# A change to a kernel

A Trainium2 kernel in Tile. Each change is traced through the code before it is run; then its result is given, and at the end why.

## The inputs

From the reference program:

~~~python
D_MODEL = 1024
BATCH = 1
SEQ = 1024
DEPTH = 1
HEAD_DIM = 64
A_HEADS = 8
A_Q_RANK = 256
A_V_LATENT = 128
IDX_HEADS = 8
IDX_DIM = 64
B_HEADS = 8
D_FF = 2816
MAX_TOPK = 256
Q_BLOCK = 128
ROPE_THETA = 10000.0
EPS = 1e-6
A_WIDTH = A_HEADS * HEAD_DIM
B_WIDTH = B_HEADS * HEAD_DIM
IN_SPLITS = (A_Q_RANK, HEAD_DIM, A_V_LATENT, IDX_DIM, IDX_HEADS,
             B_WIDTH, B_WIDTH, B_WIDTH, D_MODEL, D_MODEL)
IN_COLS = sum(IN_SPLITS)
kernel_name = 'hybrid_dsa_stickbreak_macaron'
_drawn_inputs = setup_inputs
def setup_inputs(seed: int = 0) -> dict:
    key = jax.random.key(seed)
    ks = jax.random.split(key, 24)
    f32 = jnp.float32
    def w(k, shape, fan_in):
        return jax.random.normal(k, shape, f32) * (fan_in ** -0.5)
    def gain(k, shape):
        return 1.0 + 0.02 * jax.random.normal(k, shape, f32)
    L = DEPTH
    return {
        'x': jax.random.normal(ks[0], (BATCH, SEQ, D_MODEL), f32),
        'positions': jnp.broadcast_to(jnp.arange(SEQ, dtype=jnp.int32), (BATCH, SEQ)),
        'g_ffn1': gain(ks[1], (L, D_MODEL)),
        'w1_gate': w(ks[2], (L, D_MODEL, D_FF), D_MODEL),
        'w1_up': w(ks[3], (L, D_MODEL, D_FF), D_MODEL),
        'w1_down': w(ks[4], (L, D_FF, D_MODEL), D_FF),
        'g_mix': gain(ks[5], (L, D_MODEL)),
        'w_in': w(ks[6], (L, D_MODEL, IN_COLS), D_MODEL),
        'g_cq': gain(ks[7], (L, A_Q_RANK)),
        'w_uq_a': w(ks[8], (L, A_Q_RANK, A_WIDTH), A_Q_RANK),
        'w_q_idx': w(ks[9], (L, A_Q_RANK, IDX_HEADS * IDX_DIM), A_Q_RANK),
        'g_q_a': gain(ks[10], (L, HEAD_DIM)),
        'g_k_a': gain(ks[11], (L, HEAD_DIM)),
        'w_uv_a': w(ks[12], (L, A_HEADS, A_V_LATENT, HEAD_DIM), A_V_LATENT),
        'w_o_a': w(ks[13], (L, A_WIDTH, D_MODEL), A_WIDTH),
        'w_o_b': w(ks[14], (L, B_WIDTH, D_MODEL), B_WIDTH),
        'w_out': w(ks[15], (L, D_MODEL, D_MODEL), D_MODEL),
        'g_ffn2': gain(ks[16], (L, D_MODEL)),
        'w2_gate': w(ks[17], (L, D_MODEL, D_FF), D_MODEL),
        'w2_up': w(ks[18], (L, D_MODEL, D_FF), D_MODEL),
        'w2_down': w(ks[19], (L, D_FF, D_MODEL), D_FF),
    }
def setup_inputs(seed=0):
    import zlib
    import numpy as np
    out = dict(_drawn_inputs(seed))
    spreads = {}
    factors = {'g_ffn1': 5.455, 'g_mix': 5.095, 'g_cq': 8.0, 'g_q_a': 8.0, 'g_k_a': 8.0, 'g_ffn2': 7.616}
    for name, (base, spread) in spreads.items():
        noise = np.random.default_rng([zlib.crc32(name.encode()), seed]).standard_normal(out[name].shape)
        drawn = base * np.exp(spread * noise) if base else spread * noise
        out[name] = __import__('jax').numpy.asarray(drawn.astype(out[name].dtype))
    for name, factor in factors.items():
        out[name] = (out[name] * factor).astype(out[name].dtype)
    return out
~~~

## The kernel

This version passes the check below. Parts that the changes do not touch are left out, as marked.

~~~python
from contextlib import ExitStack
from collections import defaultdict
from math import prod
import random
import concourse.bass as bass
import concourse.tile as tile
from concourse import mybir
from concourse._compat import with_exitstack
from concourse.masks import make_identity
F32 = mybir.dt.float32
F32R = mybir.dt.float32r
I32 = mybir.dt.int32
# ... lines 13 to 19 left out
PSUM = bass.MemoryType.PSUM
DRAM = bass.MemoryType.DRAM
PE, DVE, ACT, POOL, SP = "PE", "DVE", "Activation", "Pool", "SP"
P = 128
S = 1024
D = 1024
NT = S // P
ND = D // P
DFF = 2816
NF = DFF // P
H = 8
HD = 64
QR = 256
# ... lines 33 to 38 left out
C_CQ, C_KA, C_QB, C_KB, C_VB, C_GA, C_GB = 0, 256, 520, 1032, 1544, 2056, 3080
# ... lines 40 to 57 left out
    def __init__(self, weave, tiles, tag, bufs, shape=(P, 512), dt=F32):
        self.weave, self.tiles, self.tag, self.bufs, self.shape, self.dt, self.live = weave, tiles, tag, bufs, list(shape), dt, []
# ... lines 60 to 67 left out
        w.held[t.tensor.name] = holds
        self.live = (self.live + [t])[-self.bufs:]
# ... lines 70 to 73 left out
class Weave:
    HOP = 0.15
    def __init__(self, nc):
# ... lines 77 to 79 left out
        self.by, self.held, self.marks = {}, defaultdict(int), {}
        self.streams, self.own, self.last = [], None, 0.0
# ... lines 82 to 104 left out
        by = self.by.get(name)
        return 0.0 if by == eng else 0.35 if by == PE else self.HOP
    def flush(self):
        traced = self.nc.cur_bb.bb.instructions
        for i in traced[self.seen:]:
            eng = str(i.engine).split(".")[-1]
# ... lines 111 to 123 left out
            else:
# ... lines 125 to 132 left out
                if not any(a.space == PSUM for a in outs + ins) and (max(a.free_size() for a in outs + ins) > H or eng == DVE and len(reads) > 1):
                    pace = 0.5 if len(reads) < 2 else 0.1
                    if eng == POOL:
                        self.shared = self.shared[-3:] + [(t, t + cost)]
                        self.free[DVE] += (1 - pace) * min(cost, max(self.sbuf - t, 0.0))
                    if eng == DVE:
                        for a, z in self.shared:
                            cost += max(min((z - max(a, t)), (t + cost - max(a, t)) / pace), 0.0) * (1 - pace)
                        self.sbuf = t + cost
                t += cost
                self.free[eng] = self.last = t
# ... lines 144 to 170 left out
        return t
    def spawn(self, gen, rank=1, own=None):
        s = Stream(gen, rank, own or self.own)
        self.streams.append(s)
        self.step(s)
        return s
    def step(self, s):
        own, self.own = self.own, s.own
        try:
            s.need = next(s.gen)
            if not isinstance(s.need, tuple):
                s.need = s.need,
        except StopIteration:
            self.flush()
            s.end = self.last + self.HOP
            self.streams.remove(s)
        self.own = own
    def run(self, own):
        while any(s.own == own for s in self.streams):
            self.flush()
            best = None
            for s in self.streams:
                eng, *needs = s.need
                ready = max(self.when(needs, eng), s.since)
                if ready < float("inf"):
                    rank = next((n for n in needs if isinstance(n, int)), s.rank if eng == PE else min(s.rank, 1))
                    slack = next((n for n in needs if isinstance(n, float)), 0.0)
                    key = max(ready, self.free[eng] if eng != SP else 0.0), rank, ready + slack
                    if best is None or key < best[0]:
                        best = key, s
            assert best, [(s.gen.__name__, s.need) for s in self.streams]
            best[1].since = best[0][0]
            self.step(best[1])
@with_exitstack
def trunk(ctx, tc, x, positions, g_ffn1, w1_gate, w1_up, w1_down, g_mix, w_in, g_cq, w_uq_a, w_q_idx,
          g_q_a, g_k_a, w_uv_a, w_o_a, w_o_b, w_out, g_ffn2, w2_gate, w2_up, w2_down, inv_freq, out):
    nc = tc.nc
    cst = ctx.enter_context(tc.tile_pool(name="cst", bufs=1))
    small = ctx.enter_context(tc.tile_pool(name="small", bufs=4))
    dram = ctx.enter_context(tc.tile_pool(name="dram", bufs=1, space=DRAM))
    ctx.enter_context(tc.tile_pool(name="edge", bufs=1, side="right")).tile([P, 8], F32, name="edger")
    outer = ctx.enter_context(tc.tile_pool(name="outer", bufs=1, side="right"))
    def rawt(name):
        return outer.tile([P, 1024], F32, tag="raw", name=name, bufs=2)
    def wt(name):
        return outer.tile([P, 1024], F32R, tag="w", name=name, bufs=4)
    hpool = []
    def ht(name, dt=F32R):
        return hpool[-1].tile([P, 1024], dt, tag="h", name=name, bufs=16)
    def sm(name, n=1, dt=F32, bufs=4):
        return small.tile([P, n], dt, name=name, bufs=bufs)
    cst.tile([P, 24], F32, name="edgel")
    ident = cst.tile([P, P], F32, name="ident")
    make_identity(nc, ident)
    cst.tile([P, 16], F32, name="pad")
    mhalf = cst.tile([P, H], F32, name="mhalf")
    nc.vector.memset(mhalf, -0.5)
    def column(g, n, name):
        t = cst.tile([P, n], F32, name=name)
        nc.sync.dma_start(t, g[0].rearrange("(k p) -> p k", p=P))
        return t
    def rsqrt(ss, n, dim):
        ms = sm("ms", n)
        nc.vector.tensor_scalar(ms, ss, 1.0 / dim, EPS, op0=ALU.mult, op1=ALU.add)
# ... lines 235 to 244 stand in the diff
        nc.gpsimd.tensor_tensor(wl[:, 0:n], raw[:, 0:n], f32(wh[:, 0:n]), op=ALU.subtract)
        return wh, wl
    def kview(k, n):
        return lambda raw: (raw[:, 0:k * n].rearrange("p (k f) -> p k f", k=k), k * n)
    def wcols(w, c0, n, k0, k, nm, **kw):
        return split(w[0, k0 * P:(k0 + k) * P, c0:c0 + n].rearrange("(k p) f -> p k f", p=P), nm, kview(k, n), **kw)
    def mm3(ps, ah, al, bh, bl, first, last):
        nc.tensor.matmul(ps, ah, bh, start=first, stop=False)
        nc.tensor.matmul(ps, ah, bl, start=False, stop=False)
        nc.tensor.matmul(ps, al, bh, start=False, stop=last)
    def chunks(nk):
        first = 512 if nk - 512 >= 256 or nk <= 512 else nk - 256
        return [(c0, min(first, nk) if not c0 else nk - first) for c0 in range(0, nk, first)]
    def in_turn(*sources):
        order = [f for n in range(max(n for f, n in sources)) for f, m in sources if n < m]
        at = [0]
        def tile_(name):
            at[0] += 1
            return order[(at[0] - 1) % len(order)](name)
        return tile_
    def banks(psum, first=None):
        at = [0]
        def bank(name, letter=None):
            if letter is None:
                letter = "abcd"[at[0] % 4]
                at[0] += 1
            return (first if first and letter == "a" else psum).tile([P, 512], F32, tag=letter, name=name, bufs=2)
        return bank
    def normed(xs, nm, place):
        xn = []
        for t, xt in enumerate(xs):
            xnt = place(f"{nm}xn{t}")
            ss = sm("ss")
            nc.scalar.activation(xnt, xt, AF.Square, accum_out=ss)
            rs = rsqrt(ss, 1, D)
            nc.vector.tensor_scalar(xnt, xt, rs, None, op0=ALU.mult)
            xn.append(xnt)
        return xn
    def turned(xn, k, bank):
        ps = bank("pst")
        for j in range(4):
            nc.tensor.transpose(ps[:, j * P:(j + 1) * P], xn[j][:, k * P:(k + 1) * P], ident)
        return ps
    def turned_half(xn, gcol, bank, half, hi, lo, ks=range(ND)):
        cols = slice(half * 512, half * 512 + 512)
        for k in ks:
            ps = turned(xn, k, bank)
            nc.scalar.activation(hi[k][:, cols], ps, AF.Copy, scale=gcol[:, k:k + 1])
            nc.vector.scalar_tensor_tensor(lo[k][:, cols], ps, gcol[:, k:k + 1], f32(hi[k][:, cols]),
                                           op0=ALU.mult, op1=ALU.subtract)
    def parts(nm):
        return [ht(f"{nm}hi{k}") for k in range(ND)], [ht(f"{nm}lo{k}") for k in range(ND)]
    FACTORS = {1: ("A11", "B11"), 2: ("A12", "B21"), 3: ("S4", "B22"), 4: ("A22", "T4"),
               5: ("S1", "T1"), 6: ("S2", "T2"), 7: ("S3", "T3")}
    HI, LO = slice(0, 512), slice(512, 1024)
    def halve(t, src, eng=None):
        nc.scalar.activation(t[:, HI], src, AF.Copy)
        (eng or nc.gpsimd).tensor_tensor(t[:, LO], src, f32(t[:, HI]), op=ALU.subtract)
        return t
    class Right:
        ROWS = {"B11": (0, 0), "B21": (0, 1), "B12": (1, 0), "B22": (1, 1)}
        def __init__(self, g, bank, gains, yt, ct, tt, ts, spare, nm):
            self.g, self.bank, self.gains, self.yt, self.ct = g, bank, gains, yt, ct
            self.tt, self.ts, self.spare, self.nm = tt, ts, spare, nm
# ... lines 309 to 312 left out
        def gain(self, first=0):
            rows = self.gains(f"{self.nm}g")[0:ND, 0:P]
            nc.sync.dma_start(rows, self.g[0].rearrange("(k p) -> k p", p=P))
# ... lines 316 to 318 left out
            nc.tensor.transpose(ps, rows, ident[0:ND, 0:ND])
# ... lines 320 to 331 left out
        def norm(self, t):
            xt = self.x[t]
            for c, out_ in ((slice(0, 1024), xt),) if self.half else ((HI, self.y[0, 0][t]), (LO, self.y[0, 1][t])):
# ... lines 335 to 338 left out
        def turn(self, n, letters="abcd", less=None, between=0, also=None):
            if n not in self.B:
                self.operands(n)
            rows, out = self.y[self.ROWS[n]], []
            for k in range(4):
                ps = self.bank("pst", letters[k % len(letters)])
                for j in range(4):
                    nc.tensor.transpose(ps[:, j * P:(j + 1) * P], rows[j][:, k * P:(k + 1) * P], ident)
# ... lines 347 to 351 left out
                self.keep([(t[:, HI], ps)])
                self.less([t[:, LO]], [ps], [f32(t[:, HI])])
# ... lines 354 to 371 left out
        def kept(self):
            both = [f32(self.ts(f"{self.nm}raw{k}")) for k in range(4)]
            self.raw = {"T1": [t[:, LO] for t in both], "T3": [t[:, HI] for t in both]}
        def kept2(self):
            self.raw["T4"] = [self.ct(f"{self.nm}r21{k}") for k in range(4)]
        def low(self, n, eng):
            if n not in self.B:
                self.operands(n)
            for t, r in zip(self.B[n], self.raw[n]):
                nc.scalar.activation(t[:, HI], r, AF.Copy)
            for t, r in zip(self.B[n], self.raw[n]):
                eng.tensor_tensor(t[:, LO], r, f32(t[:, HI]), op=ALU.subtract)
    def loader(raw, nm):
        def load(w, f, name):
# ... lines 386 to 389 left out
        return load
    def ffn_in(nm, R, wg, wu, raw, op, sums, ct, bank, staged, rows, first=None, beside=lambda n, ins: None):
        B, load = R.B, loader(raw, nm)
        def left_sides(rs, name, pinned, early=False):
            A11, A12, A21, A22 = (r[:, q] for r in rs for q in (HI, LO))
            O = {n: op(f"{name}{n}") for n in ("A11", "S2", "S3", "S1", "A12", "A22", "S4")}
            s1, s2, s3, s4 = (sums(f"{name}s{n}") for n in range(1, 5))
            in_turn_ = tc.keep_in_program_order if pinned else lambda i: i
            if early:
                halve(O["A11"], A11)
            def rest():
# ... lines 401 to 404 left out
                for n, src in (("A11", A11), ("S2", s2), ("S3", s3), ("S1", s1), ("A12", A12), ("A22", A22), ("S4", s4))[early:]:
                    halve(O[n], src)
                return O
            return rest if early else rest()
        def times(a, b, ps, start=True):
            for k in range(4):
                c, l = slice(k * P, (k + 1) * P), slice(512 + k * P, 512 + (k + 1) * P)
                nc.tensor.matmul(ps, a[:, c], b[k][:, HI], start=start and k == 0, stop=False, skip_group_check=True)
                nc.tensor.matmul(ps, a[:, c], b[k][:, LO], start=False, stop=False, skip_group_check=True)
                ins = nc.tensor.matmul(ps, a[:, l], b[k][:, HI], start=False, stop=k == 3, skip_group_check=True)
            return ins
        def mul(O, n, ps, start=True):
            a, b = FACTORS[n]
            beside("1675243".index(str(n)), times(O[a], B[b], ps, start))
        def products(O, name, nxt):
# ... lines 420 to 432 left out
            tc.keep_in_program_order(nc.vector.tensor_add(u3, u3, pd))
# ... lines 434 to 441 left out
        def opening(raws, rows, nxt):
            A = [dict(zip(("A11", "A12", "A21", "A22"), (r[:, q] for r in rs for q in (HI, LO)))) for rs in raws]
# ... lines 444 to 473 left out
            for t, n in enumerate((("A11",), ("A12",), (), ())):
                R.keep(copies[1 + 2 * t:3 + 2 * t], nc.vector)
                if 4 - t <= len(rows):
                    R.stat(rows[t + len(rows) - 4])
# ... lines 478 to 480 left out
            S = {n: sums(f"{nm}s{n}") for n in ("S1", "S2", "S3", "S4")}
            A11, A12, A21, A22 = (A[1][n] for n in ("A11", "A12", "A21", "A22"))
            nc.vector.tensor_add(S["S1"], A21, A22)
            nc.vector.tensor_sub(S["S2"], S["S1"], A11)
            A[1].update(S)
            for t in rows:
# ... lines 487 to 501 left out
            nc.gpsimd.tensor_sub(S["S3"], A11, A21)
            nc.gpsimd.tensor_sub(S["S4"], A12, S["S2"])
            left(1, "S3")
            R.less(r["T2"], R.turn("B22", "bcdc"), r["T1"])
            R.low("T1", nc.gpsimd)
            half(0, 1, 0, "d")
            half(1, 1, 0, "b")
            R.low("T2", nc.vector)
            left(1, "S4", "A22")
            half(0, 1, 1)
            gate(0, 1)
            half(1, 1, 1)
            gate(1, 1)
            R.less(r["T3"], r["T2"], r["T3"])
            pb = bank("pb", "b")
            up(6, pb)
            R.low("T3", nc.vector)
            nc.vector.tensor_add(u2, u2, pb)
            nxt = nxt()
            pd = bank("pd", "d")
            up(5, pd)
            u3 = ct(f"{nm}u3")
            nc.vector.tensor_add(u3, u2, pd)
            R.less(r["T4"], r["T4"], r["T2"])
            pc = bank("pc", "c")
            up(7, pc)
            R.low("T4", nc.vector)
            nc.vector.tensor_mul(sg[0, 0], sg[0, 0], pa)
            nc.vector.tensor_add(u3, u3, pc)
            nxt = nxt()
            up(3, pd, False)
            c12 = ct(f"{nm}c12")
            nc.vector.tensor_add(c12, u2, pd)
            up(4, pc, False)
            nc.vector.tensor_add(u2, u2, pc)
            return [sg[0, 0], sg[0, 1], sg[1, 0], sg[1, 1]], (None, c12, u2, u3), nxt
        def silu(c):
            sg = ct(f"{nm}sg")
            nc.scalar.activation(sg, c[0], AF.Silu)
            for t in c[1:]:
                nc.scalar.activation(t, t, AF.Silu)
            return sg, *c[1:]
        def finish(p, H, S):
            (a11, a21, a12, a22), (s1, s2, s3) = H, S
            nc.vector.tensor_add(s1, a21, a22)
            nc.vector.tensor_sub(s2, s1, a11)
            nc.vector.tensor_sub(s3, a11, a21)
            nc.vector.tensor_sub(a21, a12, s2)
            for n, t in enumerate((a11, a12, a22, s1, s2, s3, a21)):
                nc.sync.dma_start(staged[p][n * P:(n + 1) * P, :], t)
        def lefts(p, e, pinned=False, early=False):
            if p == NF // 2:
                return None
            return left_sides([load((wg, wu)[e], 2 * p + q, f"{nm}{e}r{p}") for q in range(2)], f"{nm}{e}{p}", pinned, early)
        for p in range(NF // 2):
            if not p:
                first = first or [[load(w, q, f"{nm}{e}r0") for q in range(2)] for e, w in enumerate((wg, wu))]
                with tc.manual_schedule(engines={e.engine for e in (nc.tensor, nc.vector, nc.scalar, nc.gpsimd)}):
                    H, u, nxt = opening(first, rows, lambda: lefts(1, 0, early=True))
            else:
                for e, w in enumerate((wg, wu)):
                    u, nxt = products(nxt, f"{nm}{e}", lambda: lefts(p + e, 1 - e, True))
                    if not e:
                        H = silu(u)
            for a, b in zip(H, u):
                if b is not None:
# ... lines 568 to 573 stand in the diff
            src = sums(f"{nm}{n}{p}r")
            nc.sync.dma_start(src, staged[p][STAGED[n] * P:(STAGED[n] + 1) * P, :])
            return halve(op(f"{nm}{n}{p}"), src, eng)
        def rows(f, c=slice(0, 1024)):
            return wd[0, f * P:(f + 1) * P, c]
        def wraw(parts, name):
            t = raw(name)
            at = 0
            for src in parts:
                n = src.shape[-1]
                nc.sync.dma_start(t[:, at:at + n], src)
                at += n
            return t
        def feed(n, p):
            V = nc.vector
            if n == 0:
                w1, w2 = wraw([rows(2 * p)], f"{nm}w1"), wraw([rows(2 * p + 1)], f"{nm}w2")
                t2, t4 = op(f"{nm}T2"), op(f"{nm}T4")
                a, b = sums(f"{nm}t2"), sums(f"{nm}t4")
                V.tensor_sub(a, w1[:, Bl], w1[:, A])
                V.tensor_sub(a, w2[:, Bl], a)
                V.tensor_sub(b, w2[:, A], a)
                return (left("S2", p), halve(t2, a, V)), (left("A22", p, V), halve(t4, b, V))
            if n == 1:
                w1 = wraw([rows(2 * p)], f"{nm}w1")
                t1, b11 = op(f"{nm}T1"), op(f"{nm}B11")
                a = sums(f"{nm}t1")
                V.tensor_sub(a, w1[:, Bl], w1[:, A])
                return (left("S1", p), halve(t1, a, V)), (left("A11", p, V), halve(b11, w1[:, A], V))
            if n == 2:
                w1 = wraw([rows(2 * p, Bl), rows(2 * p + 1, Bl)], f"{nm}w1")
                t3, b22 = op(f"{nm}T3"), op(f"{nm}B22")
                a = sums(f"{nm}t3")
                V.tensor_sub(a, w1[:, Bl], w1[:, A])
                return (left("S3", p), halve(t3, a, V)), (left("S4", p, V), halve(b22, w1[:, Bl], V))
            src = sums(f"{nm}b21")
            nc.sync.dma_start(src, rows(2 * p + 1, A))
            return (left("A12", p), halve(op(f"{nm}B21"), src, V)),
        def onto(x_, ps):
            nc.vector.scalar_tensor_tensor(x_, ps, 0.5, x_, op0=ALU.mult, op1=ALU.add)
        def add(x_, t):
            return lambda: nc.vector.tensor_add(x_, x_, t)
        u2, later = [], []
        for n, ps_ in enumerate(((6, 4), (5, 1), (7, 3), (2,))):
            ps = [[bank(f"p{q}", "abcd"[m]) for m in range(4)] for q in ps_]
            last = NF // 2 - 1
            for p in range(NF // 2):
                for q, (S, T) in enumerate(feed(n, p)):
                    for m in range(4):
# ... lines 623 to 629 stand in the diff
                after(n, p)
            half = []
            for m in range(4):
                x11, x12, x21, x22 = (xs[t][:, c] for t in (m, m + 4) for c in (A, Bl))
                if n < 3:
                    s_ = aux(f"{nm}half{n}")
                    nc.scalar.activation(s_, ps[0][m], AF.Copy, scale=0.5)
                    half.append(s_)
                if n == 0:
                    onto(x21, ps[1][m])
                elif n == 1:
                    onto(u2[m], ps[1][m])
                    onto(x11, ps[1][m])
                    later += [add(x21, u2[m]), add(u2[m], s_), add(x12, u2[m]), add(x22, u2[m])]
                elif n == 2:
                    onto(x12, ps[1][m])
                    later += [add(x21, s_), add(x22, s_)]
                else:
                    onto(x11, ps[0][m])
            u2 = u2 or half
            after(n, None)
    def due(n, p):
        return {(0, 4): 4, (0, 5): 5, (0, 6): 6, (0, 7): 7, (1, 0): 0, (1, 1): 1, (1, 2): 2, (1, 3): 3}.get((n, p))
    xd, x2d = (dram.tile([S, D], F32, name=n) for n in ("xd", "x2d"))
    staged = [[dram.tile([7 * P, 512], F32, name=f"staged{n}{p}") for p in range(NF // 2)] for n in range(2)]
    qkd = {nm: dram.tile([512, S], F32, name=f"{nm}d") for nm in ("qh", "ql", "kh", "kl")}
    vd = dram.tile([S + 1, 512], F32, name="vd")
    gd = dram.tile([2 * D, S], F32, name="gd")
    qad = dram.tile([S, D], F32, name="qad")
    kad = [dram.tile([P, S], F32, name=f"ka{p}d") for p in "hl"]
    vad = [dram.tile([P, S], F32, name=f"va{p}d") for p in "hl"]
    vhd = dram.tile([S, 2 * H * HD], F32, name="vhd")
    ybd = [dram.tile([512, S], F32, name=f"yb{p}d") for p in "hl"]
    obd, md = dram.tile([D, S], F32, name="obd"), dram.tile([D, 512], F32, name="md")
    roped, ropeqd = (dram.tile([P, 1024], F32, name=n) for n in ("roped", "ropeqd"))
    cqd = [dram.tile([P, 1024], F32, name=f"cqd{n}") for n in range(2)]
    bd = dram.tile([P, 4224], BF16, name="bd")
    columns = {f"wg{g}": C_GA + g * P for g in (*range(ND, 2 * ND), *range(ND))}
    columns.update((f"wqk{base}{pr}", base + pr * P) for pr in range(4) for base in (C_QB, C_KB))
    split_of = {nm: [dram.tile([P, 1024], F32, name=f"{nm}{part}d") for part in "hl"] for nm in columns}
    rows_of = w_in[0].rearrange("(k p) f -> p k f", p=P)
    put_high, put_low = nc.scalar.dma_start, nc.gpsimd.dma_start
    def latents_of(W, t, ps, ks=range(ND)):
        m = slice(t * P, (t + 1) * P)
        for k in ks:
            wh, wl = (w[:, (k % 4) * QR:(k % 4 + 1) * QR] for w in W[k // 4])
            mm3(ps, h2h[k][:, m], h2l[k][:, m], wh, wl, k == 0, k == ND - 1)
    def latents_normed(c, ps):
        ss = sm("ss")
        nc.scalar.activation(c, ps, AF.Square, accum_out=ss)
        rs = rsqrt(ss, 1, QR)
        nc.vector.tensor_scalar(c, ps, rs, None, op0=ALU.mult)
    def ring(pool):
        op = in_turn((wt, 4), (lambda name: pool.tile([P, 1024], F32R, tag="r", name=name, bufs=NR), NR))
        raw = in_turn((rawt, 2), (lambda name: pool.tile([P, 1024], F32, tag="raw", name=name, bufs=2), 2))
        return op, raw
    def of(pool, tag, bufs, n=1024, dt=F32):
        return lambda name: pool.tile([P, n], dt, tag=tag, name=name, bufs=bufs)
    NR, NC_ = 5, 12
    ctx1, ctxf = ExitStack(), ExitStack()
    fpsum = ctxf.enter_context(tc.tile_pool(name="psf", bufs=1, space=PSUM))
    with tc.tile_pool(name="ring1", bufs=1) as rpool, tc.tile_pool(name="s1", bufs=1) as spool, tc.tile_pool(name="ps1", bufs=1, space=PSUM) as psum:
        op, raw = ring(rpool)
        bank = banks(psum, fpsum)
        sums, pair = of(spool, "s", 5, 512), of(spool, "pair", 2, 512, F32R)
        with tc.tile_pool(name="t1", bufs=1, side="right") as tpool, tc.tile_pool(name="c1", bufs=1) as cpool:
# ... lines 696 to 700 left out
            R = Right(g_ffn1, bank, fp(op), fp(in_turn((c5, 5), (c3, 3))), early, tt, ts, fp(in_turn((pair, 2), (ct, 2))), "a")
# ... lines 702 to 705 left out
            for k, n in enumerate(splits):
                agenda[n].append("split")
                agenda[n + 1].append("store")
                agenda[splits[k - 4] + 3 if k > 3 else k].append("load")
            def behind(ins, *others):
                for o in others:
                    tc.add_manual_dep(o.ins, ins.ins.name, mybir.DependencyInfo(
                        mybir.DependencyClass.Sync, mybir.DependencyReason.DATA), reason="pace")
            def beside(n, ins):
                at, turn[0] = turn[0], turn[0] + 1
                for step in agenda.pop(at, ()):
                    if step == "load":
# ... lines 718 to 720 left out
                        behind(ins, nc.sync.dma_start(raw.rearrange("p (k f) -> p k f", f=P),
                                                      rows_of[:, c // P:(c + 512) // P, columns[nm]:columns[nm] + P]))
                    elif step == "split":
                        nm, c, raw = held.pop(0)
                        hi = late("swh")
                        behind(ins, nc.scalar.activation(hi, raw, AF.Copy))
                        nc.vector.tensor_tensor(raw, raw, f32(hi), op=ALU.subtract)
                        halved.append((nm, c, raw, hi))
                    else:
                        nm, c, raw, hi = halved.pop(0)
                        behind(ins, *(nc.sync.dma_start(d[:, c:c + 512], part)
                                      for d, part in zip(split_of[nm], (f32(hi), raw))))
            def rows(t):
                xs.append(fp(tt if t > 3 else ts)(f"x{t}"))
                nc.sync.dma_start(xs[t], x[0, t * P:(t + 1) * P, :])
            load = loader(raw, "a")
            for t in range(4):
                rows(t)
                if t == 1:
                    R.gain(20)
            first = [[load(w, q, f"a{e}r0") for q in range(2)] for e, w in enumerate((w1_gate, w1_up))]
            for t in range(4, NT):
                rows(t)
            gcolm = column(g_mix, ND, "gcolm")
            gcolq = column(g_cq, QR // P, "gcolq")
            R.place(xs[0:4], 0)
            R.stat(0)
            for t in range(4):
                if t < 3:
                    R.stat(t + 1)
                R.norm(t)
            R.second = lambda: R.place(xs[4:8], 1, sums)
            ffn_in("a", R, w1_gate, w1_up, raw, op, sums, ct, bank, staged[0], range(4), first, beside)
            assert not agenda and not held and not halved and not pieces
        hpool.append(tc.tile_pool(name="hpool", bufs=1, side="right"))
        hstack = ExitStack()
        hpool[0] = hstack.enter_context(hpool[0])
        pool = ctx1.enter_context(tc.tile_pool(name="x1", bufs=1))
        lat = of(ctx1.enter_context(tc.tile_pool(name="lat", bufs=1, side="right")), "c", 4, 512)
        sx = of(pool, "n", 4)
        def rope_tables():
            rope = sx("rope")
            cos2 = rope[:, 0:512].rearrange("p (t d) -> p t d", t=NT)
            sin2 = rope[:, 512:1024].rearrange("p (t d) -> p t d", t=NT)
            ropeq = sx("ropeq")
            qcos = ropeq[:, 0:512].rearrange("p (t d) -> p t d", t=NT)
            qsin = ropeq[:, 512:1024].rearrange("p (t d) -> p t d", t=NT)
            posi = cst.tile([P, NT], I32, name="posi")
            nc.sync.dma_start(posi, positions[0].rearrange("(t p) -> p t", p=P))
            posf = cst.tile([P, NT], F32, name="posf")
            tc.keep_in_program_order(nc.vector.tensor_copy(posf, posi))
            freq = pool.tile([P, 32], F32, name="freq")
            nc.sync.dma_start(freq, inv_freq.partition_broadcast(P))
            gq = pool.tile([P, HD], F32, name="gq")
            nc.sync.dma_start(gq, g_q_a[0].partition_broadcast(P))
            tmp = sx("ropet")
            ang, n_, nh, nl = (tmp[:, j * 256:(j + 1) * 256] for j in range(4))
            a3 = lambda a: a.rearrange("p (t d) -> p t d", t=NT)
            nc.vector.tensor_mul(a3(ang), bc(posf, 2, 32), bc(freq, 1, NT))
            MAG = 12582912.0
            nc.vector.tensor_scalar(n_, ang, 1.0 / TWO_PI, MAG, op0=ALU.mult, op1=ALU.add)
            nc.vector.tensor_scalar(n_, n_, -MAG, None, op0=ALU.add)
            nc.vector.tensor_scalar(nh, n_, 1.0 / 2048, MAG, op0=ALU.mult, op1=ALU.add)
            nc.vector.tensor_scalar(nh, nh, -MAG, 2048.0, op0=ALU.add, op1=ALU.mult)
            nc.vector.tensor_sub(nl, n_, nh)
            for c in _pieces(TWO_PI, (10, 23, 36)):
                for part in (nh, nl):
                    nc.vector.scalar_tensor_tensor(ang, part, -c, ang, op0=ALU.mult, op1=ALU.add)
            def wrap(a, m):
                nc.vector.tensor_scalar(m, a, PI, -TWO_PI, op0=ALU.is_gt, op1=ALU.mult)
                nc.vector.tensor_add(a, a, m)
                nc.vector.tensor_scalar(m, a, -PI, TWO_PI, op0=ALU.is_lt, op1=ALU.mult)
                nc.vector.tensor_add(a, a, m)
            P32 = 3.1415925
            wrap(ang, n_)
            nc.vector.tensor_scalar(nh, ang, PI / 2, None, op0=ALU.add)
            wrap(nh, n_)
            for a in (ang, nh):
                nc.vector.tensor_scalar(a, a, P32, -P32, op0=ALU.min, op1=ALU.max)
            nc.scalar.activation(sin2[:, :, 32:64], a3(ang), AF.Sin)
            nc.vector.tensor_scalar(sin2[:, :, 0:32], sin2[:, :, 32:64], -1.0, None, op0=ALU.mult)
            nc.scalar.activation(cos2[:, :, 0:32], a3(nh), AF.Sin)
            nc.vector.tensor_copy(cos2[:, :, 32:64], cos2[:, :, 0:32])
            tc.keep_in_program_order(nc.vector.tensor_scalar(gq, gq, HD ** -0.5, None, op0=ALU.mult))
            nc.vector.tensor_mul(qcos, cos2, bc(gq, 1, NT))
            for a in range(2):
                nc.vector.tensor_mul(qsin[:, :, a * 32:a * 32 + 32], sin2[:, :, a * 32:a * 32 + 32],
                                     bc(gq[:, (1 - a) * 32:(1 - a) * 32 + 32], 1, NT))
            for t, d in ((rope, roped), (ropeq, ropeqd)):
                nc.sync.dma_start(d, t)
        xs = [pool.tile([P, 1024], F32, tag="x", name=f"x{t}", bufs=8) for t in range(NT)]
        h2, rows = [], []
        def keep_rows(ts):
            for t in ts:
                nc.sync.dma_start(xd[t * P:(t + 1) * P, :], xs[t])
        def after(n, p):
            t = due(n, p)
            if t is not None:
                tc.keep_in_program_order(nc.sync.dma_start(xs[t], x[0, t * P:(t + 1) * P, :]))
            if n == 1 and p == 3:
                rope_tables()
            if n == 2 and p is None:
                h2.extend(parts("m"))
            if n == 3 and p == 3:
                rows.extend(normed(xs[4:8], "m1", sx))
                keep_rows(range(4, NT))
            if n == 3 and p in range(5, 9):
                turned_half(rows, gcolm, bank, 1, *h2, range(2 * p - 10, 2 * p - 8))
# ... lines 829 to 837 stand in the diff
        nc.sync.dma_start(Rwi.rearrange("p (k f) -> p k f", k=ND), rows_of[:, :, C_KA + 256:C_KA + NW])
        h2h, h2l = h2
        rows = normed(xs[0:4], "m0", sx)
        def latent_rows(half, banks_):
            for q in range(0, 4, 2):
                c = lat(f"cqn{half}{q}")
                for j in range(2):
                    latents_normed(c[:, j * QR:(j + 1) * QR], banks_(q + j))
                put_low(cqd[half][:, q * QR:(q + 2) * QR], c)
        def one(q):
            ps = bank("pscq")[:, 0:QR]
            latents_of(Wcq, 4 + q, ps)
            return ps
        latent_rows(1, one)
        outer_ = in_turn(*[(lambda name, letter=letter: bank(name, letter), 1) for letter in "ab"])
        turned_half(rows, gcolm, outer_, 0, *h2)
        four = [bank("pscq", "cd"[q % 2])[:, 0:QR] for q in range(4)]
        for k in range(ND):
            for q in range(4):
                latents_of(Wcq, q, four[q], (k,))
        latent_rows(0, lambda q: four[q])
        keep_rows(range(4))
        ctx1.close()
    STEP = 2.0 ** -12
    WI = cst.tile([P, NT, H], F32, name="WI")
    groups = ((4, 3, 2), (7, 6, 5))
    order = groups[0] + groups[1]
    boff = {}
    o = 0
    for i in order:
        boff[i] = o
        o += (i + 1) * P
    fp = tc.tile_pool(name="sf", bufs=1)
    psm = tc.tile_pool(name="psm", bufs=1, space=PSUM)
    with fp as fpool, psm as psum, tc.manual_schedule(
            engines={nc.tensor.engine, nc.vector.engine, nc.scalar.engine, nc.gpsimd.engine}):
        weave = Weave(nc)
        give, spawn, mark = weave.give, weave.spawn, weave.mark
        ended = [0.0]
        def place(name, side, t=0.0):
            stack, used, t = ExitStack(), [], max(ended + [t])
            pool = stack.enter_context(tc.tile_pool(name=name, bufs=1, side=side))
            def tiles(name, tag, bufs, dt=F32, shape=(P, 1024)):
                used.append(pool.tile(list(shape), dt, tag=tag, name=name, bufs=bufs))
                weave.base[used[-1].tensor.name] = t
                return used[-1]
            def close():
                weave.flush()
                assert not any(weave.held[u.tensor.name] for u in used), name
                ended.append(max(weave.done[u.tensor.name] for u in used) + weave.HOP)
                stack.close()
            tiles.close = close
            return tiles
        def tiles_of(pool):
            return lambda name, tag, bufs, dt, shape: pool.tile(list(shape), dt, tag=tag, name=name, bufs=bufs)
        def ring_of(place, tag, bufs, shape=(P, 1024), dt=F32):
            return Ring(weave, place, tag, bufs, shape, dt)
        ubank, vbank, wbank = (ring_of(tiles_of(psum), tag, bufs, (P, 512)) for tag, bufs in (("u", 3), ("v", 2), ("w", 1)))
        fbank = ring_of(tiles_of(fpsum), "a", 2, (P, 512))
        evr = ring_of(tiles_of(fpool), "ev", 3, (P, 512), F32R)
        oraw, ow = ring_of(tiles_of(outer), "raw", 2), ring_of(tiles_of(outer), "w", 4, dt=F32R)
        keep = place("ss", "right", 9.0)
        junks = [keep(f"junk{e}", f"junk{e}", 1, dt) for e, dt in (("v", U8), ("a", BF16))]
        hidden = keep("hidden", "hidden", 1, mybir.dt.int8, (P, S))
        score, here, HQ, KV, QA, BIAS, UV, VT, Y = {}, {}, [], [], {}, {}, [], {}, []
        def weights(w, c0, n, k0, k, nm, raws=None, ws=None, before=None):
            def stream():
# ... lines 905 to 914 left out
                rv, m = kview(k, n)(raw)
                nc.sync.dma_start(rv, w[0, k0 * P:(k0 + k) * P, c0:c0 + n].rearrange("(k p) f -> p k f", p=P))
# ... lines 917 to 930 left out
        class Feed:
            def __init__(self, *of):
                self.todo, self.coming, self.last = list(of), [], None
            def __call__(self):
                while self.todo and len(self.coming) < 3:
                    last, self.last = self.last, "got" + self.todo[0][-1]
                    self.coming.append(weights(*self.todo.pop(0), before=last))
# ... lines 938 to 940 left out
        sets = [(w_in, base + pr * P, P, 0, ND, f"wqk{base}{pr}") for pr, (base, *_) in todo]
        beside_v = [f"wqk{base}{pr}" for pr, (base, *_) in (todo[0], todo[4])]
        sets[4:4] = [(w_in, C_VB + 256, 256, 4 * j, 4, f"wvb1{j}") for j in range(2)]
        sets += [(w_in, C_GA + g * P, P, 0, ND, f"wg{g}") for g in gates]
# ... lines 945 to 960 left out
        def proj_v(n):
# ... lines 962 to 965 left out
            else:
                W = Wvb
# ... lines 968 to 1063 left out
        def fillers():
# ... lines 1065 to 1080 left out
            for g in gates:
# ... lines 1082 to 1085 left out
                for half in range(2):
# ... lines 1087 to 1090 left out
                    if g == gates[-1] and half:
                        mark("rows")
# ... lines 1093 to 1099 left out
        def topk(group, gi):
# ... lines 1101 to 1104 left out
            T, cand, m = tl("T", I32), tl("cand", I32), tl("m", I32)
# ... lines 1106 to 1127 left out
            def by_sign(bits):
                yield DVE
                nc.vector.tensor_scalar(T, T, -2147483648, None, op0=ALU.bitwise_or)
                for bit in bits:
                    nc.vector.tensor_scalar(cand, T, 1 << bit, None, op0=ALU.bitwise_or)
# ... lines 1133 to 1144 left out
                    nc.vector.scalar_tensor_tensor(T, m, bit, T, op0=ALU.logical_shift_left, op1=ALU.bitwise_or)
                nc.vector.tensor_scalar(T, T, 0x7FFFFFFF, None, op0=ALU.bitwise_and)
            nc.vector.memset(T, 0)
# ... lines 1148 to 1151 left out
            nc.vector.tensor_scalar(lo16, T, 0xFFFF, None, op0=ALU.bitwise_and)
            nc.vector.tensor_scalar(hi16, T, 16, None, op0=ALU.logical_shift_right)
# ... lines 1154 to 1158 left out
            Tf, cf = T.bitcast(F32), cand.bitcast(F32)
# ... lines 1160 to 1246 left out
        oraw.live = list(Rka)
        for raw in Rka:
            weave.held[raw.tensor.name] = 1
        weave.own = "more"
        ow.live = [w for W in Wvb for w in W]
# ... lines 1252 to 1267 left out
        def split_out(ps, hi, lo, scale=1.0, gain=None):
# ... lines 1269 to 1276 left out
        def latents():
            rows = [sring(f"cqn{half}") for half in range(2)]
            for half in (1, 0):
                nc.sync.dma_start(rows[half], cqd[half])
                nc.sync.dma_start(*((rope, roped), (ropeq, ropeqd))[1 - half])
            for half in (1, 0):
                cqn, outs = rows[half], []
                cols = slice(half * 512, half * 512 + 512)
                for j in range(2):
                    yield PE, cqn, vbank
                    ps = vbank("pscqt")
                    for q in range(4):
                        nc.tensor.transpose(ps[:, q * P:(q + 1) * P], cqn[:, q * QR + j * P:q * QR + (j + 1) * P], ident)
# ... lines 1290 to 1492 left out
        def masks():
# ... lines 1494 to 1498 left out
            last = hidden[:, S - P:S]
            nc.gpsimd.affine_select(last, last, pattern=[[-1, P]], compare_op=ALU.is_gt, fill=1.0, base=0,
# ... lines 1501 to 1538 left out
        def stick(outs, left, nk):
            yield DVE, *outs, left, hidden
            back, ones = left[:, 0:nk][:, ::-1], hidden[:, S - nk:S][:, ::-1]
# ... lines 1542 to 1567 left out
        def v_loads():
            for h in range(H):
# ... lines 1570 to 1572 left out
                for t, r in ((prior, 0), (now, 1)):
                    nc.sync.dma_start(t.rearrange("p (j d) -> p j d", j=NT),
                                      vd[r:r + S, h * HD:(h + 1) * HD].rearrange("(j p) d -> p j d", p=P))
# ... lines 1576 to 1773 left out
        def latent_out(yp, g, h):
# ... lines 1775 to 1780 left out
            nc.scalar.activation(y[:, HI], yt, AF.Copy)
            yield DVE, yt, y
            nc.vector.tensor_sub(y[:, LO], yt, f32(y[:, HI]))
            give(yt)
        def latent_products(g, h, tiles, pts, outs):
            yield PE, wbank, f"vh{g}{h}", late(2)
            yp, vh = wbank("pso"), VH[g, h]
            for n, (runs, _) in enumerate(tiles):
# ... lines 1789 to 1792 left out
                for j, q, at in runs:
                    last = n == len(tiles) - 1 and (j, q, at) == runs[-1]
                    for part in (0, 512):
                        c = part + at * P
                        nc.tensor.matmul(yp[:, q * P:512], vh[j], pt[:, c:c + (4 - q) * P], start=j == 0 and not part,
                                         stop=last and part > 0, skip_group_check=True)
# ... lines 1799 to 1832 left out
        def value_rows():
            yield SP, "rows", "o"
            for half, p in order_:
                yb[half, p] = t = ht(f"yb{half}{p}")
                for n, part in ((0, HI), (1, LO)):
# ... lines 1838 to 1841 left out
        def gate_load(row, r, half, ob=False):
# ... lines 1843 to 1850 left out
            else:
                held = [source("both")]
                tiles = [held[0][:, c] for c in (HI, LO)]
# ... lines 1854 to 1858 left out
        def gated(ps, load, row, half, to):
# ... lines 1860 to 1863 left out
            yield POOL, o, load
# ... lines 1865 to 1869 left out
        def merged(ps, load, row, half, to):
            yield DVE, ps, evr, load
# ... lines 1872 to 1881 left out
        def project(nm, rows, halves, outs):
            for d in range(0, ND, 2):
# ... lines 1884 to 1886 left out
                for half in halves:
                    for e in range(2):
                        high, low = rows(half)
# ... lines 1890 to 1903 left out
        def outputs():
            yield PE, "y1", "c"
            outs = []
            yield from project("ob", lambda half: [[yb[half, p][:, part] for p in range(4)] for part in (HI, LO)], (1, 0), outs)
            yield PE, "ya00"
            yield from project("oa", lambda half: [[t[:, part] for t in Y[0]] for part in (HI, LO)], (0,), outs)
# ... lines 1910 to 1920 left out
    with ctxf, tc.tile_pool(name="ring2", bufs=1) as rpool, tc.tile_pool(name="ps6", bufs=1, space=PSUM) as psum:
        op, raw = ring(rpool)
        bank = banks(psum, fpsum)
        with tc.tile_pool(name="m0", bufs=1) as mpool:
            M0 = []
            for d in range(0, ND, 2):
                wh, wl = first.pop(0) if first else wcols(w_o_a, d * P, 2 * P, 0, 4, f"woa{d}")
                for e in range(2):
# ... lines 1929 to 1933 left out
                    for k in range(4):
                        c = slice((2 * k + e) * P, (2 * k + e + 1) * P)
                        mm3(ps, wh[:, c], wl[:, c], Y[1][k][:, HI], Y[1][k][:, LO], k == 0, k == 3)
# ... lines 1937 to 1954 left out
            def project(half, M, xs, between=None):
                for n in range(2):
# ... lines 1957 to 1968 left out
                    for j in range(0, ND, 2):
                        Ws[j] = wcols(w_out, n * 512, 512, j, 2, f"wout{half}{n}{j}", rawt=raw, wt=op)
# ... lines 1971 to 1990 left out
            def merged():
                for d in range(0, ND, 2):
# ... lines 1993 to 1995 left out
                    M1.extend(halve(tt(f"m1{d + q}"), m[:, c], nc.vector) for q, c in enumerate((HI, LO)))
            project(0, M0, x0, merged)
        sums = of(ctx3.enter_context(tc.tile_pool(name="s2", bufs=1)), "s", 7, 512)
        with tc.tile_pool(name="c2", bufs=1) as cpool:
            ct = of(cpool, "c", NC_, 512)
            x1 = residual(1)
            R = Right(g_ffn2, bank, fp(op), ct, ct, tt, ts, in_turn((sums, 3), (ct, 1)), "b")
# ... lines 2003 to 2020 left out
        with tc.tile_pool(name="x2", bufs=1) as pool:
# ... lines 2022 to 2025 left out
            def after(n, p):
                t = due(n, p)
                if t is not None:
                    tc.keep_in_program_order(nc.sync.dma_start(xs[t], x2d[t * P:(t + 1) * P, :]))
# ... lines 2030 to 2033 left out
                if n == 3 and p is None:
                    result(range(4), HI)
            ffn_out("b", xs, w2_down, raw, op, sums, of(pool, "u", 8, 512), bank, staged[1], after)
        ctx3.close()
_INS = ['x', 'positions', 'g_ffn1', 'w1_gate', 'w1_up', 'w1_down', 'g_mix', 'w_in', 'g_cq', 'w_uq_a', 'w_q_idx',
# ... lines 2039 to 2061 left out
~~~

## The check

Each version is built for the chip and then run in the instruction-level simulator with its race detector on. The run must end, and the outputs must be finite and agree with the reference within bounds. A version can fail by a data race, a semaphore race, a deadlock, NaN or inf, wrong values, a read of memory that it has not written, or a refusal by the build. The simulator fills memory that was never written with NaN and refuses most reads of bytes that still belong to an earlier tile. Tile gives a tile its slot at its first write; tiles of one tag take their slots in the order in which the code first writes them, while other ready work may be reordered; a deadlock over slots is found when the kernel is built.

## Change 1, to the kernel above

~~~diff
--- before.py
+++ after.py
@@ -235,10 +235,10 @@
         rs = sm("rs", n)
         nc.gpsimd.tensor_tensor(rs, ms, mhalf[:, 0:n], op=ALU.pow)
         return rs
-    def split(src, nm, view, rawt=rawt, wt=wt):
+    def split(src, nm, view, rawt=rawt, wt=wt, pace=lambda i: i):
         raw = rawt(nm + "r")
         rv, n = view(raw)
-        nc.sync.dma_start(rv, src)
+        pace(nc.sync.dma_start(rv, src))
         wh = wt(nm + "h")
         nc.scalar.activation(wh[:, 0:n], raw[:, 0:n], AF.Copy)
         wl = wt(nm + "l")
@@ -568,6 +568,7 @@
                     nc.vector.tensor_mul(a, a, b)
             finish(p, H, u[1:])
     STAGED = {n: i for i, n in enumerate(("A11", "A12", "A22", "S1", "S2", "S3", "S4"))}
+    product_of = {}
     def ffn_out(nm, xs, wd, raw, op, sums, aux, bank, staged, after):
         A, Bl = slice(0, 512), slice(512, 1024)
         def left(n, p, eng=None):
@@ -623,7 +624,7 @@
                         h, l = slice(m * P, (m + 1) * P), slice(512 + m * P, 512 + (m + 1) * P)
                         nc.tensor.matmul(ps[q][m], S[:, h], T[:, HI], start=p == 0, stop=False)
                         nc.tensor.matmul(ps[q][m], S[:, h], T[:, LO], start=False, stop=False)
-                        nc.tensor.matmul(ps[q][m], S[:, l], T[:, HI], start=False, stop=p == last)
+                        product_of[nm, n, p] = nc.tensor.matmul(ps[q][m], S[:, l], T[:, HI], start=False, stop=p == last)
                 for _ in range(2):
                     if later:
                         tc.keep_in_program_order(later.pop(0)())
@@ -829,9 +830,11 @@
         aux = of(pool, "u", 8, 512)
         sums = in_turn((sums, 5), (lambda name: f32(pair(name)), 2))
         ffn_out("a", xs, w1_down, raw, op, sums, aux, bank, staged[0], after)
-        Wcq = [wcols(w_in, C_CQ, QR, 4 * j, 4, f"wcq{j}", rawt=raw,
+        def late_in_tail(p):
+            return lambda load: behind(product_of["a", 3, p], load)
+        Wcq = [wcols(w_in, C_CQ, QR, 4 * j, 4, f"wcq{j}", rawt=raw, pace=late_in_tail(j),
                      wt=lambda name: rpool.tile([P, 1024], F32R, tag="r", name=name, bufs=NR)) for j in range(2)]
-        Wvb = [wcols(w_in, C_VB, 256, 4 * j, 4, f"wvb0{j}") for j in range(2)]
+        Wvb = [wcols(w_in, C_VB, 256, 4 * j, 4, f"wvb0{j}", pace=late_in_tail(2 + j)) for j in range(2)]
         Rka, Rwi = [rawt(f"wka{j}r") for j in range(2)], cst.tile([P, 8 * ND], F32, name="wir")
         for j in range(2):
             nc.sync.dma_start(Rka[j].rearrange("p (k f) -> p k f", k=4), rows_of[:, 4 * j:4 * j + 4, C_KA:C_KA + 256])
~~~

### Trace

1. Hunks in order.
   - `split` gains `pace=lambda i: i` and wraps its SP load in it. It touches the raw tile's first write only.
   - `product_of = {}` is a Python dict in `trunk` and allocates nothing.
   - In `ffn_out`, the third matmul's handle is stored under `[nm, n, p]`. Operands, bank and start/stop flags stay the same.
   - After `ffn_out("a", ...)`, `late_in_tail(p)` is defined. The two `Wcq` loads get `pace` 0 and 1, and the two `Wvb` loads get 2 and 3. Tags involved are "raw" (outer and ring), "r" with 5 slots and "w" with 4. Shapes and indices do not change.

2. Does `pace` reach `split`? `wcols(w, c0, n, k0, k, nm, **kw)` ends in `split(..., nm, kview(k, n), **kw)`. For `Wcq`, kw holds rawt, pace and wt, all of them parameters of `split`. For `Wvb` it holds pace alone, so rawt and wt take their defaults. The other printed `wcols` calls, such as `wcols(w_out, ..., rawt=raw, wt=op)`, keep the identity. The result of `pace(...)` is discarded, so it does not matter that `behind` returns None.

3. Are the names bound when they are used? `behind` is defined in the body of `with tc.tile_pool(name="t1", ...)`. A `with` makes no scope, so it is a local of `trunk`, and that block ran earlier. The lambda that `late_in_tail` returns closes over it and is called at once inside `split`. `product_of` is bound before `def ffn_out` and is only item-assigned inside it, so the closure resolves it.

4. Do the keys exist? `ffn_out("a", ...)` has returned by then. The pass list is `((6, 4), (5, 1), (7, 3), (2,))`, so n = 3 is the single product 2.
   - NF = 22, so p runs 0..10 and last = 10.
   - At n = 3, p = 0, `feed` returns one pair, hence q = 0 only. m runs 0..3 and each trip overwrites the key, so the handle kept is the m = 3 matmul into `ps[0][3]`.
   - p = 1, 2, 3 go the same way, and p = 10 stores a handle never asked for.
   - In passes n = 0..2 two pairs overwrite as well, and nothing reads those keys. Keys ("a", 3, 0) to ("a", 3, 3) are all present.
   - The later call with nm = "b" writes keys that no printed line reads.

5. Which way does the edge point? `behind(ins, *others)` runs `tc.add_manual_dep(o.ins, ins.ins.name, ...)`. In the passing use, `ins` is what `times` returns, the last `nc.tensor.matmul` of a product, and `o` is, in the load and store steps, a `nc.sync.dma_start` just issued after it. The new use has the same kinds in the same places: a matmul traced earlier and an SP DMA traced later. Both objects carry `.ins`. The edge makes the load wait for the matmul. The reverse reading would already put a cycle into each split and store of `beside`, because the store reads what follows the matmul. The class is Sync, so a semaphore wait on PE's completion is generated.

6. Could the edge close a cycle by data? Product (3, p) needs `left("A12", p)`, loaded from `staged[p]`, and the b21 source from `w1_down`. It also needs their halved op tiles and bank slots released by the evacuations of pass 2. All of these are traced before `Wcq`. None reads a `Wcq` or `Wvb` tile, so every data edge and the new edge point backwards in the code.

7. Could it close a cycle by slots? Four tags need a look.
   - Ring and outer "raw": `ffn_out` calls `raw` through `wraw` at n = 0 (2 per p), n = 1 and n = 2 (1 per p each), that is 22 + 11 + 11 = 44 times. At n = 3 it uses `sums` instead. No n = 3 matmul therefore waits for a raw slot, whoever holds it. The four loads take raw slots after the 44 earlier ones, and `Rka` takes two outer slots after the `Wvb` raws.
   - "r": pass 3 makes two op tiles per p, 22 in all, split over "w" and "r". `Wcq` writes four "r" tiles (2 highs, 2 lows) into 5 slots.
   - "w": `Wvb` writes four tiles into 4 slots.
   Tiles of a tag are first written in code order, so every pass 3 operand gets its slot before any `Wcq` or `Wvb` half of its own tag. Those halves wait on operands up to p = 10, which depend on nothing after the loads. The chain wvb raw -> activation and Pool subtract -> release -> `Rka` load runs forward, and the new edge only delays its start.

8. Could the SP queue hang? Suppose the wcq0 load is at the head of SP, waiting for product (3, 0), with the DMA for that product's A12 behind it. That needs an emission order in which the load precedes the product's own predecessors. The edge makes the product a predecessor of the load, and the staged loads are predecessors of the product, so any dependency-respecting order puts them first. The load of `wcq1` waits for (3, 1), whose A12 DMA might be emitted after the `wcq0` load. The wait at the head is then on (3, 0), which needs only earlier DMAs, so SP moves on. The same holds for (3, 2) and (3, 3).

9. Do pinned instructions conflict? The `keep_in_program_order` loads of `xs` fall at n = 0 and 1, and `later` adds are popped two per p at the start of pass 3; pass 2 left 8 of them. `add` works on `x21` or `x22` through Vector and reads none of the new tiles. In `after`, `keep_rows(range(4, NT))` at (3, 3) stores `xs` and also precedes the loads in code. No conflict follows.

10. Was any ordering lost? The load is the same instruction writing the same raw tile, and the activation and Pool subtract still read it through tile tracking. An added wait removes none. The full DMA increment of 16 still gates the readers, which is the Trainium skill's condition for landed data ("DMA: Bandwidth & Descriptors").

11. Are the operands legal, and is the block shared? No operand was added. The printed lines open no loop, critical section or `manual_schedule` between pass 3 and the loads, so the named matmul is in the same traced run. The left-out lines before `behind` cannot alter the arguments, and space is unchanged.

12. Weighing: no fault was found. The riskiest addition is the SP load held behind a late matmul, a possible slot or queue deadlock. It is closed by `product_of[nm, n, p] = nc.tensor.matmul(...)`, traced before every gated load, and by pass 3 taking no raw slot (`src = sums(f"{nm}b21")`). The forecast is that the version passes, with loads merely starting later.

Verdict before the run: it passes the check (chance of passing: 91 in 100).

### Result

The version passed the check.

## Why change 1 passed

A near version deadlocked:

~~~text
DeadlockException: Deadlock detected!
Tile wqk10320h_7056 (needed by I-7058, InstDMACopy from kernel.py::912) is waiting for a slot of tag 'w' of pool 'outer' (bufs=4); all of that tag's slots are held by wvb00h_5997, wvb00l_5999, wvb01h_6003, wvb01l_6005.
Tile aB21_5976 (needed by I-5977, InstActivation from kernel.py::301) is waiting for a slot of tag 'r' of pool 'ring1' (bufs=5); all of that tag's slots are held by aA1210_5973, wcq0h_5663, wcq0l_5665, wcq1h_5693, wcq1l_5695.
Tile wqk5200h_7052 (needed by I-7054, InstDMACopy from kernel.py::912) is waiting for a slot of tag 'raw' of pool 'outer' (bufs=2); all of that tag's slots are held by wka0r_6007, wka1r_6008.
[cut]
~~~

From that version to this one (the hunks that bear on the fault; 4 others are left out):

~~~diff
--- before.py
+++ after.py
@@ -822,7 +823,4 @@
             if n == 2 and p is None:
                 h2.extend(parts("m"))
-            if n == 3 and p in (0, 1):
-                Wcq.append(wcols(w_in, C_CQ, QR, 4 * p, 4, f"wcq{p}", rawt=raw, pin=tc.keep_in_program_order,
-                                 wt=lambda name: rpool.tile([P, 1024], F32R, tag="r", name=name, bufs=NR)))
             if n == 3 and p == 3:
                 rows.extend(normed(xs[4:8], "m1", sx))
@@ -833,5 +831,9 @@
         sums = in_turn((sums, 5), (lambda name: f32(pair(name)), 2))
         ffn_out("a", xs, w1_down, raw, op, sums, aux, bank, staged[0], after)
-        Wvb = [wcols(w_in, C_VB, 256, 4 * j, 4, f"wvb0{j}") for j in range(2)]
+        def late_in_tail(p):
+            return lambda load: behind(product_of["a", 3, p], load)
+        Wcq = [wcols(w_in, C_CQ, QR, 4 * j, 4, f"wcq{j}", rawt=raw, pace=late_in_tail(j),
+                     wt=lambda name: rpool.tile([P, 1024], F32R, tag="r", name=name, bufs=NR)) for j in range(2)]
+        Wvb = [wcols(w_in, C_VB, 256, 4 * j, 4, f"wvb0{j}", pace=late_in_tail(2 + j)) for j in range(2)]
         Rka, Rwi = [rawt(f"wka{j}r") for j in range(2)], cst.tile([P, 8 * ND], F32, name="wir")
         for j in range(2):
~~~

The most fragile place is tag `r` of `ring1`, with NR = 5. `Wcq` takes four `r` tiles and keeps them until `latents_of` has read them for the rows `xs[0:4]`. Those rows are complete only after `onto(x11, ps[0][m])`, at the end of pass 3.

The deciding rule is the stated Tile rule that tiles of one tag are first written in code order. Here `ffn_out("a", ...)` stands before `Wcq = [wcols(...)`, so all 22 operand tiles of pass 3 come ahead of the `Wcq` halves in their tags. The new edge, `behind(product_of["a", 3, p], load)`, makes a load wait for an earlier matmul, whose own needs are all traced before that load.

The near version called `wcols` inside `after`, at n == 3 and p in (0, 1). Its message shows `wcq0h`, `wcq0l`, `wcq1h` and `wcq1l` holding four `r` slots and `aA1210` the fifth, while `aB21_5976` waits. `in_turn` gives w,r,w,r,w,r,w,r,r, so a pair can fall wholly on `r`. The matmul that would release `aA1210` needs that B21, and `Wcq` is released only after the pass: a cycle. The waits on `w` and `raw` are likely consequences. Tile found it at build, so no program existed.

On a chip. No chip run of this version is shown, and a pass in the simulator leaves that open.

The trace in hindsight. The forecast was right. Step 7 decided it: "every pass 3 operand gets its slot before any `Wcq` or `Wvb` half of its own tag", with step 6 showing that the edges point backwards.

Step 5 gives a false reason: "because the store reads what follows the matmul". The store reads `f32(hi)` and `raw`, whose data come from `w_in`; they follow the matmul only through the very edge being tested. A reversed edge would therefore form no data cycle by that argument. The pass agrees with the direction chosen but does not prove it.

Recounted and correct: 44 raw calls, 22 operand tiles, 8 left-over adds. The result settles the slot and queue deadlock doubts of steps 7 and 8 for the build and simulator. No second fault was named.

To carry over. When a long-lived tile's load is moved or paced around a loop sharing its ring, count the slots left for the loop while that tile is held, including a trip whose two operands both fall on that tag. Where those slots are too few and the tile's release needs the loop's end, check that the tile is first written after the loop's last tile of that tag, or give the tag more slots.
